# A change to a kernel

A Trainium2 kernel in raw Bass. Each change is traced through the code before it is run; then its result is given, and at the end why.

## The inputs

From the reference program:

~~~python
D_MODEL = 1024
BATCH = 1
SEQ = 1024
DEPTH = 2
CHUNK = 64
N_MEM = 256
Q_BLOCK = 128
RMS_EPS = 1e-6
S5_WIDTH = 512
S5_GROUP = 16
S5_GROUPS = S5_WIDTH // S5_GROUP
S5_STATE = 64
S5_DT_MIN = 1e-3
S5_DT_MAX = 1e-1
MLA_HEADS = 8
MLA_NOPE = 64
MLA_ROPE = 32
MLA_QK = MLA_NOPE + MLA_ROPE
MLA_V = 64
MLA_WIDTH = MLA_HEADS * MLA_V
MLA_Q_LORA = 256
MLA_KV_LORA = 128
ROPE_BASE = 10000.0
M2_INNER = 2 * D_MODEL
M2_HEADDIM = 64
M2_HEADS = M2_INNER // M2_HEADDIM
M2_GROUPS = 4
M2_STATE = 128
M2_CONV = 4
M2_CHUNK = 128
M2_CONV_DIM = M2_INNER + 2 * M2_GROUPS * M2_STATE
M2_DT_MIN = 1e-3
M2_DT_MAX = 1e-1
MEM_HEADS = 4
MEM_HD = 128
MEM_WIDTH = MEM_HEADS * MEM_HD
N_EVEN = (DEPTH + 1) // 2
N_ODD = DEPTH // 2
EVEN_SPLITS = (S5_WIDTH, S5_WIDTH, MLA_Q_LORA, MLA_KV_LORA, MLA_ROPE, MLA_WIDTH, MEM_WIDTH, MEM_WIDTH)
EVEN_IN = sum(EVEN_SPLITS)
EVEN_OUT = S5_WIDTH + MLA_WIDTH + MEM_WIDTH
ODD_SPLITS = (M2_INNER, M2_CONV_DIM, M2_HEADS, MEM_WIDTH, MEM_WIDTH)
~~~

The reference program's inputs, by name, type and shape:

~~~text
x: float32 [1, 1024, 1024]
mem: float32 [1, 256, 1024]
positions: int32 [1, 1024]
norm_g: float32 [2, 1024]
mem_norm_g: float32 [2, 1024]
mem_w_kv: float32 [2, 1024, 1024]
mem_q_norm_g: float32 [2, 128]
mem_k_norm_g: float32 [2, 128]
ev_w_in: float32 [1, 1024, 2976]
ev_w_out: float32 [1, 1536, 1024]
s5_a_re: float32 [1, 32, 64]
s5_a_im: float32 [1, 32, 64]
s5_log_dt: float32 [1, 32]
s5_b_re: float32 [1, 32, 64, 16]
s5_b_im: float32 [1, 32, 64, 16]
s5_c_re: float32 [1, 32, 16, 64]
s5_c_im: float32 [1, 32, 16, 64]
s5_d: float32 [1, 512]
s5_glu_w: float32 [1, 512, 512]
s5_glu_b: float32 [1, 512]
mla_q_a_norm_g: float32 [1, 256]
mla_w_uq: float32 [1, 256, 768]
mla_kv_a_norm_g: float32 [1, 128]
mla_w_ukv: float32 [1, 128, 1024]
mla_q_norm_g: float32 [1, 96]
mla_k_norm_g: float32 [1, 96]
od_w_in: float32 [1, 1024, 6176]
od_w_out: float32 [1, 2560, 1024]
m2_conv_w: float32 [1, 4, 3072]
m2_conv_b: float32 [1, 3072]
m2_dt_bias: float32 [1, 32]
m2_a_log: float32 [1, 32]
m2_d: float32 [1, 32]
m2_norm_g: float32 [1, 2048]
~~~

## The kernel

This version passes the check below. Parts that the changes do not touch are left out, as marked.

~~~python
import math
from contextlib import ExitStack
import concourse.bass as bass
import numpy as np
from concourse import mybir
F32 = mybir.dt.float32
F32R = mybir.dt.float32r
I32 = mybir.dt.int32
ALU = mybir.AluOpType
ACT = mybir.ActivationFunctionType
X = mybir.AxisListType.X
P = 128
D = 1024
S = 1024
TT = S // P
KD = D // P
NM = 256
MT = NM // P
# ... lines 19 to 27 left out
QL, KL_ = 256, 128
HEADS, HD, GRP, NS, CONV = 32, 64, 4, 128, 4
INNER = 2048
HG = HEADS // GRP
GW = INNER // GRP
AH, AD = 4, 128
EV = dict(u=0, za=512, cq=1024, ckv=1280, kr=1408, zb=1440, qm=1952, zm=2464)
OD = dict(z=0, xs=2048, b=4096, c=4608, dt=5120, qm=5152, zm=5664)
NSLOT = 3
TWO_PI = 2 * math.pi
PI_A = 6.28125
PI_B = float(np.float32(np.round((TWO_PI - PI_A) * 2.0**21) / 2.0**21))
PI_C = float(np.float32(TWO_PI - PI_A - PI_B))
MAGIC = 1.5 * 2.0**23
PI_LOW = 3.1415925
SMALL = [
    ("ident", 128), ("tri", 128), ("iota", 128), ("ones", 1), ("sgn", 1), ("nsgn", 1), ("qag", 2), ("kvag", 1),
    ("s5d", 4), ("glub", 4), ("mqg", 2), ("mkg", 2), ("convw", 96), ("convb", 24),
]
class Plan:
    def __init__(self):
        self.n = 0
        self.base = {}
        self.units = []
        self.unit_last = {}
        self.gate_last = {}
        self.att = {}
        for layer in range(2):
            self.jobs(("mT", layer), MT)
            for i, name in enumerate(KV_UNITS):
# ... lines 58 to 68 stand in the diff
                self.jobs(("qss", layer, half), 1)
                self.attention(("mem", layer, half))
                if layer and not half:
                    self.jobs(("cs",), 1)
                self.unit((layer, f"om{half}"), TT)
            if layer == 0:
                self.unit((0, "u0"), 2)
                self.unit((0, "u1"), 2)
                for q in range(NQ):
                    self.jobs(("s5", q), 5)
                    self.unit((0, S5_UNITS[q]), 2)
                    self.jobs(("s5y", q), 1)
                self.unit((0, "zb0"), 2)
                self.jobs(("krT",), 1)
                self.unit((0, "zb1"), 2)
                self.jobs(("glu",), NQ)
                self.jobs(("lss",), 1)
                for half in range(2):
                    self.unit((0, f"oa{half}"), TT)
                for p in range(4):
                    if p == 0:
                        self.jobs(("qkv", 0), TT)
                        self.jobs(("qkT", 0), 4)
                    self.attention(("mla", p))
                    if p % 2:
                        self.unit((0, f"ob{p // 2}"), TT)
# ... lines 95 to 101 stand in the diff
                        self.unit_of_jobs((1, f"xs{g}{n}"), self.base["x", g, 2 * n + 1])
                    for n in range(2):
                        self.unit_of_gates((1, f"z{g}{n}"), 8 * g + 4 * n + 3)
                    self.jobs(("R", g, 0), 1)
                    self.jobs(("CB0", g), 1)
                    for c in range(TT):
                        self.jobs(("Y", g, c), 1)
                        if c < TT - 1:
                            self.jobs(("R", g, c + 1), 1)
                        self.jobs(("SC", g, c), 1)
                    if g < GRP - 1:
                        self.unit((1, f"bc{g + 1}"), 2)
                    for half in range(2):
                        self.jobs(("yT", g, half), TT // 2)
                        self.unit((1, f"oc{g}{half}"), TT)
    def jobs(self, key, count):
        self.base[key] = self.n
        self.n += count
    def unit(self, key, count):
        self.base[key] = self.n
        self.n += count
        self.unit_last[len(self.units)] = self.n - 1
        self.units.append(key)
    def qkv(self, p, t):
        return self.att["mla", p - 1, "QKV", t] if p else self.base["qkv", 0] + t
    def qkt(self, p, n):
        return self.att["mla", p - 1, "QKT", n] if p else self.base["qkT", 0] + n
    def unit_of_jobs(self, key, last):
        self.unit_last[len(self.units)] = last
# ... lines 131 to 142 left out
Z_BEFORE = 4
Z_AFTER = (2, 1, 2, 1, 2, 1, 2, 1)
def z_jobs_after(c):
    n0 = Z_BEFORE + sum(Z_AFTER[:c])
# ... lines 147 to 168 left out
def build(nc, a, out):
    plan = Plan()
    J = plan.base
    UNIT = {key: n for n, key in enumerate(plan.units)}
    with ExitStack() as ctx:
# ... lines 174 to 181 left out
        RAW = at("RAW", 96 * KB, [UE])
# ... lines 183 to 185 left out
        def scr(name, kb, shape, dt=F32):
            return at(name, SCR + int(kb * KB), shape, dt)
# ... lines 188 to 233 left out
        MEM = scr("MEM", 16, [MT, D])
# ... lines 235 to 237 left out
        KM = scr("KM", 44, [MT, AH * AD])
        KSQ = scr("KSQ", 48, [MT, AH * AD])
        VM = scr("VM", 52, [MT, AH * AD])
        KTM = scr("KTM", 56, [AH, NM])
        k_ss = scr("k_ss", 60, [MT * AH])
        k_rs = scr("k_rs", 60.5, [MT * AH])
# ... lines 244 to 249 left out
        PTM = [scr(f"PTM{i}", 42 + i, [MT, P]) for i in range(2)]
        YM = [scr(f"YM{i}", 44 + i, [2 * AD]) for i in range(2)]
# ... lines 252 to 299 left out
        ANG = scr("ANG", 58, [TT, HR])
        ANG2 = scr("ANG2", 58.5, [TT, HR])
        ANG3 = scr("ANG3", 59, [TT, HR])
        POS = scr("POS", 59.5, [TT], I32)
        POSF = scr("POSF", 59.5 + 0.03125, [TT])
        INV = scr("INV", 59.5625, [HR])
        krss = scr("krss", 59.75, [TT])
        lss = scr("lss", 60, [2, TT])
        rsq = scr("rsq", 60.125, [TT])
        rskv = scr("rskv", 60.25, [TT])
        GQB = scr("GQB", 60.5, [QK])
        GKB = scr("GKB", 61, [QK])
        YL = [scr(f"YL{i}", 62 + 0.5 * i, [P]) for i in range(2)]
        QR = at("QR", 0 * KB, [TT, 2, QK])
        KN = at("KN", 6 * KB, [TT, 2, NOPE])
        VL = [at("VL0", 10 * KB, [TT, 2, VD]), scr("VL1", 12, [TT, 2, VD])]
        SQ = at("SQ", 14 * KB, [TT, 2, QK])
        KF = at("KF", 20 * KB, [TT, 2, QK])
        RT = at("RT", 26 * KB, [TT, 2, HR])
        RT2 = at("RT2", 27 * KB, [TT, 2, HR])
        QT = at("QT", 28 * KB, [2, S])
        KT = at("KT", 36 * KB, [2, S])
        PL = [at(f"PL{i}", (44 + 4 * i) * KB, [S]) for i in range(2)]
        PTL = [at(f"PTL{i}", (52 + 4 * i) * KB, [TT, P]) for i in range(2)]
        QKS = scr("QKS", 61.5, [2, TT * 2])
        KRT = scr("KRT", 44, [S])
        YBh = scr("YBh", 44, [S], F32R)
        YBl = scr("YBl", 48, [S], F32R)
        YBh2 = at("YBh2", 60 * KB, [S], F32R)
        YBl2 = scr("YBl2", 52, [S], F32R)
# ... lines 330 to 336 stand in the diff
        CT = scr("CT", 36, [S])
        BM = scr("BM", 40, [TT, P])
        MD = scr("MD", 44, [HG, P])
        etot = scr("etot", 48, [TT, HEADS])
        ecs = scr("ecs", 49, [TT, HEADS])
        wst = scr("wst", 50, [TT, HEADS])
        XD = scr("XD", 51, [GW])
        XW = scr("XW", 53, [GW])
        HS = scr("HS", 55, [GW])
        T1 = scr("T1", 57, [GW])
        T2 = scr("T2", 59, [GW])
        CBM = scr("CBM", 61, [P])
        ycs = scr("ycs", 61.5, [TT])
        ycr = scr("ycr", 61.625, [TT])
        GNB = scr("GNB", 62, [GW])
        YCh = scr("YCh", 32, [2, S], F32R)
        YCl = scr("YCl", 40, [2, S], F32R)
        DTT = scr("DTT", 60, [S])
        DTA = scr("DTA", 46, [TT, HEADS])
        DTB = scr("DTB", 47, [TT, HEADS])
        DTC = scr("DTC", 51, [TT, HEADS])
        DTD = scr("DTD", 48, [TT, HEADS])
        ABC = scr("ABC", 49, [HEADS])
        DBB = scr("DBB", 49.25, [HEADS])
        PS = ctx.enter_context(nc.psum_tensor("PS", [P, NSLOT + 1, 1024], F32))
        def slot(j):
            return PS[:, j % NSLOT, :]
        def sem(name):
            return ctx.enter_context(nc.semaphore(name))
# ... lines 366 to 395 left out
        km_ready = sem("km_ready")
# ... lines 397 to 439 left out
        pe_sees, act_sees, pool_sees, dve_sees, sp_sees = (Sees() for _ in range(5))
        att_index = {}
        for key in plan.att:
# ... lines 443 to 449 left out
        def _(pe):
# ... lines 451 to 453 left out
            def unit_begin(key):
                pe.wait_ge(w_lo, pe_sees(w_lo))
                u = UNIT[key] % 2
# ... lines 457 to 499 left out
            def transposes(j, sources):
                acquire(j)
                for i, src in enumerate(sources):
                    n = src.shape[1]
                    ins = pe.transpose(slot(j)[0:n, i * P:i * P + P], src, ident)
                ins.then_inc(filled(j), 1)
            def attention(key, qt, kt, v, p_sb, pt_sb, y_sb, nk, kdim, vd):
                A = att_index[key]
                for step in range(2 * TT + 5):
                    for what, i in attention_steps(step, key):
# ... lines 510 to 537 left out
                        else:
                            pe.wait_ge(yn_ready, pe_sees(yn_ready))
# ... lines 540 to 548 left out
                                WUKV[:, p * 256:(p + 1) * 256], start=True, stop=True)
                ins.then_inc(filled(j), 1)
            def qkt_turn(p, n):
                if n == 0:
                    pe.wait_ge(qk_final, pe_sees(qk_final))
                src = QR if n < 2 else KF
                transposes(plan.qkt(p, n),
                           [src[:, t, h, :] for t in range(4 * (n % 2), 4 * (n % 2) + 4) for h in range(2)])
            def narrow_feature(j, w, c0, n, width):
                wv = [x[:, 0:KD * width].rearrange("p (k n) -> p k n", k=KD) for x in w]
                acquire(j)
                for half in range(2):
                    for k in range(KD):
                        for c, (p, q) in enumerate(TRI3):
                            ins = pe.matmul(slot(j)[0:n, half * 512:half * 512 + 512], wv[p][:, k, c0:c0 + n],
                                            (XTh, XTl)[q][:, k, half * 512:half * 512 + 512],
                                            start=(k == 0 and c == 0), stop=(k == KD - 1 and c == 2))
                ins.then_inc(filled(j), 1)
            def narrow_turn(j, src, n):
                acquire(j)
                for t in range(TT):
                    ins = pe.transpose(slot(j)[:, t * n:t * n + n], src[0:n, t * P:t * P + P], ident[0:n, 0:n])
                ins.then_inc(filled(j), 1)
            def mem_part(layer):
                for t in range(MT):
                    pe.wait_ge(xs_ready, pe_sees(xs_ready))
                    transposes(J["mT", layer] + t, [XS[t % 2][:, k * P:k * P + P] for k in range(KD)])
                pe.wait_ge(*drained(J["mT", layer] + MT - 1))
                for i, name in enumerate(KV_UNITS):
                    unit_token((layer, name), tiles=MT, xt=(MTh, MTl), per=MT)
# ... lines 579 to 592 stand in the diff
                    unit_token((layer, f"zm{half}"))
                    j = J["qss", layer, half]
                    acquire(j)
                    pe.wait_ge(qsq_ready, pe_sees(qsq_ready))
                    for t in range(TT):
                        for h in range(2):
                            ins = pe.matmul(slot(j)[:, 2 * t + h:2 * t + h + 1], QSQ[:, h, t * P:t * P + P],
                                            small["ones"], start=True, stop=True)
                    ins.then_inc(filled(j), 1)
                    pe.wait_ge(*drained(J["kT", layer]))
                    pe.wait_ge(*drained(J[layer, "v1"]))
                    pe.wait_ge(*drained(J[layer, f"q{half}"] + 1))
                    attention(("mem", layer, half), lambda h: QTM[:, h, :],
                              lambda h: KTM[:, 2 * half + h, :],
                              lambda b, h: VM[:, b, (2 * half + h) * AD:(2 * half + h + 1) * AD],
                              PM, PTM, YM, lambda t: MT, P, AD)
                    if layer and not half:
                        j = J["cs",]
                        pe.wait_ge(dt_ready, pe_sees(dt_ready))
                        acquire(j)
                        dflat = dav[:, :, :].rearrange("p t h -> p (t h)")
                        pe.matmul(slot(j)[:, 0:TT * HEADS], tri, dflat, start=True, stop=True)
                        pe.matmul(slot(j)[:, 512:512 + TT * HEADS], small["ones"].to_broadcast([P, P]), dflat,
                                  start=True, stop=True).then_inc(filled(j), 1)
                    pe.wait_ge(*drained(plan.att["mem", layer, half, "TR", TT - 1]))
                    unit_out((layer, f"om{half}"), [(YTMh[:, f, :], YTMl[:, f, :]) for f in range(2)])
            pe.wait_ge(consts_in, pe_sees(consts_in, 16))
            mem_part(0)
            unit_feature((0, "u0"))
            unit_feature((0, "u1"))
            for q in range(NQ):
                j = J["s5", q]
                pe.wait_ge(g_ready, pe_sees(g_ready))
# ... lines 626 to 638 left out
                pe.wait_ge(u_in, pe_sees(u_in, 16 * L))
# ... lines 640 to 651 left out
                pe.wait_ge(rin_ready, pe_sees(rin_ready))
# ... lines 653 to 662 left out
            pe.wait_ge(krt_ready, pe_sees(krt_ready))
            narrow_turn(J["krT",], KRT, ROPE)
            unit_token((0, "zb1"))
            for _ in range(NQ):
                pe.wait_ge(gelu_done, pe_sees(gelu_done))
            pe.wait_ge(glu_in, pe_sees(glu_in, 16))
# ... lines 669 to 679 left out
            pe.wait_ge(lsq_ready, pe_sees(lsq_ready))
# ... lines 681 to 687 left out
            for half in range(2):
                for _ in range(2):
                    pe.wait_ge(ya_ready, pe_sees(ya_ready))
                unit_out((0, f"oa{half}"), [(YAh[:, 2 * half + f, :], YAl[:, 2 * half + f, :]) for f in range(2)])
            pe.wait_ge(wq_ready, pe_sees(wq_ready))
            for t in range(TT):
                qkv_product(0, t)
            for n in range(4):
                qkt_turn(0, n)
            for p in range(4):
                for n in range(1, 4):
                    pe.wait_ge(*drained(plan.qkt(p, n)))
                attention(("mla", p), lambda h: QT[:, h, :], lambda h: KT[:, h, :],
                          lambda b, h: VL[p % 2][:, b, h, :], PL, PTL, YL, lambda t: t + 1, QK, VD)
                if p % 2:
                    pe.wait_ge(*drained(plan.att["mla", p, "TR", TT - 1]))
                    unit_out((0, f"ob{p // 2}"), [(YTBh[f][:, :], YTBl[f][:, :]) for f in range(2)])
            mem_part(1)
            unit_feature((1, "bc0"))
            def x_job(g, f):
                j = J["x", g, f]
                acquire(j)
                for half in range(2):
                    for k in range(KD):
                        for c, (p, q) in enumerate(TRI3):
                            ins = pe.matmul(slot(j)[:, half * 512:half * 512 + 512],
                                            wv[p][:, k, (f % 2) * P:(f % 2) * P + P],
                                            (XTh, XTl)[q][:, k, half * 512:half * 512 + 512],
                                            start=(k == 0 and c == 0), stop=(k == KD - 1 and c == 2))
# ... lines 717 to 723 stand in the diff
            def z_tile(g, n):
                unit, t = n // TT, n % TT
                m = 8 * g + n // 2
                if n % TT == 0:
                    pe.wait_ge(w_lo, pe_sees(w_lo))
                if n % 2 == 0 and m >= 2:
                    pe.wait_ge(z_free[m % 2], m // 2)
                w = UNIT[1, f"z{g}{unit}"] % 2
                o = PS[:, NSLOT, (m % 2) * 512 + (n % 2) * UC:(m % 2) * 512 + (n % 2 + 1) * UC]
                wz = [x[w][:, :].rearrange("p (k n) -> p k n", k=KD) for x in (Wh, Wl)]
                for k in range(KD):
                    for c, (p, q) in enumerate(TRI3):
                        ins = pe.matmul(o, (XTh, XTl)[p][:, k, t * P:t * P + P], wz[q][:, k, :],
                                        start=(k == 0 and c == 0), stop=(k == KD - 1 and c == 2))
                if n % 2:
                    ins.then_inc(z_full[m % 2], 1)
            def decay_sums(g, c):
                j = J["R", g, c]
                acquire(j)
                for i in range(HG):
                    hh = g * HG + i
                    ins = pe.matmul(slot(j)[:, i * P:i * P + P],
                                    dav[:, c, hh:hh + 1].to_broadcast([P, P]), tri, start=True, stop=True)
                ins.then_inc(filled(j), 1)
            def cb(o, c):
                return pe.matmul(o, BT[:, c * P:c * P + P], CT[:, c * P:c * P + P], start=True, stop=True)
            for g in range(GRP):
                pe.wait_ge(w_lo, pe_sees(w_lo))
                u = UNIT[1, f"xs{g}0"] % 2
                wv = [x[u][:, :].rearrange("p (k n) -> p k n", k=KD) for x in (Wh, Wl)]
# ... lines 754 to 769 stand in the diff
                decay_sums(g, 0)
                acquire(J["CB0", g])
                cb(slot(J["CB0", g])[:, 512:640], 0).then_inc(filled(J["CB0", g]), 1)
                pe.wait_ge(*drained(J["cT", g, 0]))
                for c in range(TT):
                    j = J["Y", g, c]
                    acquire(j)
                    if c == 0:
                        pe.wait_ge(hs_ready, pe_sees(hs_ready))
                    else:
                        pe.wait_ge(*drained(J["SC", g, c - 1]))
                    pe.matmul(slot(j)[:, 512:1024], CT[:, c * P:c * P + P], HS[:, :], start=True, stop=True)
                    if c < TT - 1:
                        decay_sums(g, c + 1)
                    pe.wait_ge(xd_ready, pe_sees(xd_ready))
                    pe.wait_ge(m_ready, pe_sees(m_ready))
                    for i in range(HG):
                        ins = pe.matmul(slot(j)[:, i * HD:i * HD + HD], MD[:, i, :], XD[:, i * HD:i * HD + HD],
                                        start=True, stop=True)
                    ins.then_inc(filled(j), 1)
                    j = J["SC", g, c]
                    acquire(j)
                    pe.wait_ge(xw_ready, pe_sees(xw_ready))
                    ins = pe.matmul(slot(j)[:, 0:GW], BM[:, c, :], XW[:, :], start=True, stop=True)
                    if c < TT - 1:
                        ins = cb(slot(j)[:, 512:640], c + 1)
                    ins.then_inc(filled(j), 1)
                    for _ in range(Z_AFTER[c]):
                        z_tile(g, zn)
                        zn += 1
                if g < GRP - 1:
                    unit_feature((1, f"bc{g + 1}"))
                for half in range(2):
                    for tp in range(TT // 2):
                        if half == 0:
                            pe.wait_ge(yc_ready, pe_sees(yc_ready, 2))
# ... lines 806 to 811 left out
        def _(act):
# ... lines 813 to 825 left out
            def begin(key):
                split(UNIT[key] + 1)
# ... lines 828 to 830 left out
            def hi(j, dst, src):
                act.wait_ge(*full(j))
                f(dst, src, ACT.Copy).then_inc(hi_ready, 1)
# ... lines 834 to 872 left out
                            qkv_out(key[1] + 1, i)
                        elif what == "QKT" and i < 2:
                            qt_out(key[1] + 1, i)
                        elif what == "TR":
                            j = plan.att[key + ("TR", i)]
                            hi(j, hi_dst(i), slot(j)[:, 0:nf * P].rearrange("p (f n) -> p f n", f=nf))
            def mem_part(layer):
                act.wait_ge(norm_in, act_sees(norm_in, 48))
                for t in range(MT):
                    act_link(f(JUNK[:, :], MEM[:, t, :], ACT.Square, accum_out=ss_m[:, t:t + 1]))
                f(trash[:, 0:1], ss_m[:, 0:1], ACT.Copy).then_inc(squares, 1)
                root(rs_m[:, 0:MT])
                for t in range(MT):
                    j = J["mT", layer] + t
                    hi(j, MTh[:, :, t * P:t * P + P], slot(j).rearrange("p (k n) -> p k n", k=KD))
                begin((layer, "k0"))
                x_squares(layer)
                for i, name in enumerate(KV_UNITS):
                    dst, half, key = (KM, VM)[i // 2], i % 2, (layer, name)
                    if i:
                        begin(key)
                    act.wait_ge(*full(J[key]))
                    f(dst[:, :, half * UC:half * UC + UC],
                      slot(J[key])[:, 0:MT * UC].rearrange("p (m n) -> p m n", m=MT), ACT.Copy
                      ).then_inc(emptied(J[key]), 1)
                    for t in (2 * i, 2 * i + 1):
                        j = J["xT", layer, t]
                        hi(j, XTh[:, :, t * P:t * P + P], slot(j).rearrange("p (k n) -> p k n", k=KD))
                root(k_rs[:, :])
# ... lines 902 to 907 stand in the diff
                    begin(key)
                    for h in range(2):
                        act.wait_ge(*full(J[key] + h))
                        f(QTM[:, h, :], slot(J[key] + h), ACT.Copy).then_inc(emptied(J[key] + h), 1)
                    if layer and not half:
                        act.wait_ge(dtp_in, act_sees(dtp_in, 48))
                        f(ABC[:, :], ABC[:, :], ACT.Exp)
                        act.wait_ge(dt_in, act_sees(dt_in))
                        f(DTC[:, :, :], DTB[:, :, :], ACT.Exp, scale=-1.0).then_inc(dt_exp, 1)
                        act.wait_ge(dt_one, act_sees(dt_one))
                        f(DTD[:, :, :], DTB[:, :, :], ACT.Ln).then_inc(dt_ln, 1)
                    key = (layer, f"zm{half}")
                    begin(key)
                    for h in range(2):
                        act.wait_ge(*full(J[key] + h))
                        f(ZM[:, 4 * h:4 * h + 4, :].rearrange("p t n -> p (t n)"), slot(J[key] + h),
                               ACT.Silu).then_inc(emptied(J[key] + h), 1)
                    act.wait_ge(*drained(J["qss", layer, half]))
                    f(sc_q[:, :, :], sc_q[:, :, :], ACT.Sqrt).then_inc(root_ready, 1)
                    attention(("mem", layer, half), PM, lambda t: MT,
                              lambda t: YTMh[:, :, t * P:t * P + P], 2, PTM)
                    if layer and not half:
                        act.wait_ge(cs_ready, act_sees(cs_ready))
                        f(ecs[:, :, :], cs[:, :, :], ACT.Exp)
                        f(etot[:, :, :], DTA[:, :, :], ACT.Exp)
                        f(DTC[:, :, :], DTB[:, :, :], ACT.Exp).then_inc(decay_ready, 1)
                    begin((layer, f"om{half}"))
            def trig(s_arg, c_arg, s, c, sign=1.0):
                act.wait_ge(ang_ready, act_sees(ang_ready))
# ... lines 937 to 1027 left out
            glu_hi(NQ - 1)
            act.wait_ge(*drained(J["lss",]))
            f(lss[:, :, :], lss[:, :, :], ACT.Sqrt).then_inc(root_ready, 1)
            act.wait_ge(rs_ready, act_sees(rs_ready))
            begin((0, "oa1"))
            for t in range(TT):
                qkv_out(0, t)
            root(QKS[:, :, :])
            for n in range(2):
                qt_out(0, n)
            for p in range(4):
                attention(("mla", p), PL, lambda t: t + 1,
                          lambda t: YTBh[p % 2][:, t * P:t * P + P].unsqueeze(1), 1, PTL)
                if p % 2:
                    begin((0, f"ob{p // 2}"))
            mem_part(1)
            def raw(g, n):
                if n in (0, 2, 4):
                    begin((1, f"bc{g}" if n == 0 else f"xs{g}{n // 2 - 1}"))
                j = J[1, f"bc{g}"] + n if n < 2 else J["x", g, n - 2]
                act.wait_ge(*full(j))
                f(XR[n % 2][:, CONV - 1:], slot(j), ACT.Copy).then_inc(emptied(j), 1)
            def z_out(g, m):
                act.wait_ge(z_full[m % 2], (8 * g + m) // 2 + 1)
                half, t = m // 4, 2 * (m % 4)
                f(ZC[:, t:t + 2, half * UC:half * UC + UC],
                  PS[:, NSLOT, (m % 2) * 512:(m % 2) * 512 + 512].rearrange("p (t n) -> p t n", t=2),
                  ACT.Copy).then_inc(z_free[m % 2], 1)
            raw(0, 0)
            raw(0, 1)
# ... lines 1058 to 1064 stand in the diff
                begin((1, f"z{g}0"))
                act.wait_ge(*full(J["cT", g, 4]))
                for m in range(Z_BEFORE // 2):
                    z_out(g, m)
                act.wait_ge(diff_ready, act_sees(diff_ready))
                f(MD[:, :, :], MD[:, :, :], ACT.Exp).then_inc(seg_ready, 1)
                for c in range(TT):
                    if c < TT - 1:
                        act.wait_ge(diff_ready, act_sees(diff_ready))
                        f(MD[:, :, :], MD[:, :, :], ACT.Exp).then_inc(seg_ready, 1)
                    for m in z_jobs_after(c):
                        z_out(g, m)
                    if c == 4:
                        begin((1, f"z{g}1"))
                for half in range(2):
                    zc = ZC[:, 4 * half:4 * half + 4, :]
                    if half == 0:
                        act.wait_ge(z_free[0], (8 * g + 8) // 2)
                        act.wait_ge(z_free[1], (8 * g + 8) // 2)
                    f(zc, zc, ACT.Silu).then_inc(zg_ready, 1)
                for t in range(TT):
                    act.wait_ge(gate_ready, act_sees(gate_ready))
                    act_link(f(XD[:, :], XM[:, t, :], ACT.Square, accum_out=ycs[:, t:t + 1]))
                f(trash[:, 0:1], ycs[:, 0:1], ACT.Copy).then_inc(gate_ss, 1)
                root(ycr[:, :])
                if g < GRP - 1:
                    raw(g + 1, 0)
                    raw(g + 1, 1)
                for half in range(2):
                    for tp in range(TT // 2):
# ... lines 1095 to 1099 left out
        def _(pool):
# ... lines 1101 to 1139 left out
            def splits(upto):
                nonlocal done
                last = min(UNIT[upto] + 1, len(plan.units) - 1)
# ... lines 1143 to 1176 left out
            for g in range(GRP):
                splits((1, f"z{g}0"))
                pool.wait_ge(*drained(J["cT", g, 4]))
# ... lines 1180 to 1194 left out
        def _(dve):
# ... lines 1196 to 1203 left out
            def lo(j, dst, hi_part, src):
                dve.wait_ge(hi_ready, dve_sees(hi_ready))
                tt(dst, src, hi_part.bitcast(F32), ALU.subtract).then_inc(emptied(j), 1)
# ... lines 1207 to 1210 left out
            def normed(src, t, rs, gain, before):
                if before is not None:
                    dve.wait_ge(*full(before))
                dve.scalar_tensor_tensor(XS[t % 2][:, :], src[:, t, :], rs[:, t:t + 1], gain[:, :],
# ... lines 1215 to 1312 left out
            def mem_part(layer):
                dve.wait_ge(norm_in, dve_sees(norm_in, 48))
                dve.wait_ge(squares, dve_sees(squares))
                rroot(rs_m[:, 0:MT], ss_m[:, 0:MT], D)
                jm = [J["mT", layer] + t for t in range(MT)]
                jx = [J["xT", layer, t] for t in range(TT)]
                for t in range(MT):
                    normed(MEM, t, rs_m, GBM, None)
                for t in range(MT):
# ... lines 1322 to 1333 left out
                step(tt(KSQ[:, :, :], KM[:, :, :], KM[:, :, :]))
                step(dve.reduce_sum(k_ss[:, :].rearrange("p (m h) -> p m h", m=MT),
                                    KSQ[:, :, :].rearrange("p m (h n) -> p m h n", h=AH), X))
                rroot(k_rs[:, :], k_ss[:, :], AD)
                km = KM[:, :, :].rearrange("p m (h n) -> p (m h) n", h=AH)
                tt(km, km, k_rs[:, :].unsqueeze(2).to_broadcast([P, MT * AH, AD])).then_inc(km_ready, 1)
                step(tt(gqk[:, :], small["mqg"][:, layer:layer + 1], small["mkg"][:, layer:layer + 1]))
                j = J["kT", layer]
                dve.wait_ge(*full(j))
                ts(KTM[:, :, :].rearrange("p h n -> p (h n)"), slot(j), gqk[:, 0:1], ALU.mult).then_inc(emptied(j), 1)
                for half in range(2):
# ... lines 1345 to 1348 left out
                    ts(sc_q[:, :, :].rearrange("p t h -> p (t h)"), slot(j)[:, 0:2 * TT], 1.0 / AD,
# ... lines 1350 to 1352 left out
                    scales(sc_q[:, :, :], AD ** -0.5)
                    dve.wait_ge(*drained(J[layer, f"zm{half}"] + 1))
                    attention(("mem", layer, half), PTM, YM, lambda t: ZM[:, t, :], lambda t: MT,
                              lambda t: YTMl[:, :, t * P:t * P + P], lambda t: YTMh[:, :, t * P:t * P + P],
                              2, AD, False)
# ... lines 1358 to 1506 left out
                glu_lo(i - 1)
            glu_lo(NQ - 1)
            j = J["lss",]
            dve.wait_ge(*full(j))
            ts(lss[:, 0, :], slot(j)[:, 0:TT], 1.0 / QL, ALU.mult, EPS, ALU.add)
            ts(lss[:, 1, :], slot(j)[:, TT:2 * TT], 1.0 / KL_, ALU.mult, EPS, ALU.add).then_inc(emptied(j), 1)
            dve.wait_ge(root_ready, dve_sees(root_ready))
            step(dve.reciprocal(rsq[:, :], lss[:, 0, :]))
            dve.reciprocal(rskv[:, :], lss[:, 1, :]).then_inc(rs_ready, 1)
            dve.wait_ge(h_in, dve_sees(h_in, 16 * TT))
            for half in range(2):
                add_h((0, f"oa{half}"))
            head_scales(0)
            for n in range(2, 4):
                kt_out(0, n)
            for p in range(4):
                scales(QKS[:, 0, :].rearrange("p (t h) -> p t h", h=2), QK ** -0.5)
                attention(("mla", p), PTL, YL, lambda t: ZB[:, t, p * P:p * P + P], lambda t: t + 1,
                          lambda t: YTBl[p % 2][:, t * P:t * P + P].unsqueeze(1),
                          lambda t: YTBh[p % 2][:, t * P:t * P + P].unsqueeze(1), 1, VD, True)
                if p % 2:
                    add_h((0, f"ob{p // 2}"))
            mem_part(1)
            for x in XR:
                step(dve.memset(x[:, 0:CONV - 1], 0.0))
            for g in range(GRP):
                def turned(i):
                    j = J["cT", g, i]
                    dve.wait_ge(*full(j))
                    dst = BM[:, :, :] if i == 0 else XM[:, :, (i - 1) * P:i * P]
# ... lines 1537 to 1549 stand in the diff
                        ins = dve.scalar_tensor_tensor(dst[:, :], x[:, k:k + S], w[:, k:k + 1], dst[:, :],
                                                       ALU.mult, ALU.add)
# ... lines 1552 to 1559 stand in the diff
                    return v.unsqueeze(2).to_broadcast([P, HG, n])
                def heads(v):
                    return v.rearrange("p (h n) -> p h n", h=HG)
                def differences(c):
                    j = J["R", g, c]
                    csb = per_head(cs[:, c, hs], P)
                    dve.wait_ge(*full(j))
                    tt(MD[:, :, :], heads(slot(j)), csb, ALU.min).then_inc(emptied(j), 1)
                    dve.wait_ge(*drained(j))
                    tt(MD[:, :, :], MD[:, :, :], csb, ALU.subtract).then_inc(diff_ready, 1)
                def masked(c):
                    dve.wait_ge(seg_ready, dve_sees(seg_ready))
                    tt(MD[:, :, :], MD[:, :, :], CBM[:, :].unsqueeze(1).to_broadcast([P, HG, P])).then_inc(m_ready, 1)
                differences(0)
                j = J["CB0", g]
                dve.wait_ge(*full(j))
                tt(CBM[:, :], slot(j)[:, 512:640], tri).then_inc(emptied(j), 1)
                dve.wait_ge(*drained(j))
                masked(0)
                for c in range(TT):
                    j = J["Y", g, c]
                    dve.wait_ge(*full(j))
                    if c < TT - 1:
                        differences(c + 1)
                    step(tt(heads(T1[:, :]), heads(slot(j)[:, 512:1024]), per_head(ecs[:, c, hs], HD)))
                    tt(T1[:, :], T1[:, :], slot(j)[:, 0:512], ALU.add).then_inc(emptied(j), 1)
                    dve.wait_ge(*drained(j))
                    dve.wait_ge(t2_ready, dve_sees(t2_ready))
                    step(tt(XM[:, c, :], T1[:, :], T2[:, :], ALU.add))
                    step(tt(heads(HS[:, :]), heads(HS[:, :]), per_head(etot[:, c, hs], HD)))
# ... lines 1590 to 1619 left out
        def _(sp):
            loaded = 0
            def load(n):
                if n:
                    sp.wait_ge(w_lo, sp_sees(w_lo))
                src, k = unit_source(plan.units[n], a)
                m = int(np.prod(src.shape[1:]))
                dst = RAW[:, 0:k * m].rearrange("p (k n) -> p k n", k=k)
                for i in range(2):
                    if len(src.shape) == 3:
                        sp.dma_start(dst[:, :, i * P:i * P + P],
                                                 src[:, i].rearrange("(k p) n -> p k n", p=P)).then_inc(raw_in, 16)
                    else:
                        ks = slice(i * k // 2, (i + 1) * k // 2)
                        sp.dma_start(dst[:, ks], src.rearrange("(k p) n -> p k n", p=P)[:, ks]).then_inc(raw_in, 16)
            def loads(upto):
                nonlocal loaded
                while loaded <= min(upto, len(plan.units) - 1):
                    load(loaded)
                    loaded += 1
# ... lines 1640 to 1647 left out
            loads(0)
            for t in range(TT):
                sp.dma_start(H[:, t, :], a["x"][t * P:t * P + P, :]).then_inc(x_in[t], 16)
            loads(UNIT[0, "om0"] + 2)
            loads(UNIT[0, "om1"] + 1)
# ... lines 1653 to 1657 left out
            loads(UNIT[0, "u1"])
            for t in range(TT):
                sp.dma_start(a["h_bounce"][t * P:t * P + P, :], H[:, t, :]).then_inc(h_out, 16)
            loads(UNIT[0, "za0"])
# ... lines 1662 to 1671 left out
            for q in range(NQ):
                yb = a["y_bounce"][q].rearrange("(g c) (s k) -> s c g k", c=SC, s=L)
                loads(UNIT[0, S5_UNITS[q]] + 1)
                sp.wait_ge(*drained(J["s5y", q]))
                for s in range(L):
                    sp.dma_start(yb[s], YB[s * SC:s * SC + SC, :, :]).then_inc(ym_out, 16)
                if q < NQ - 1:
                    load_u(q + 1)
                else:
                    sp.wait_ge(krt_ready, sp_sees(krt_ready))
                sp.wait_ge(ym_out, sp_sees(ym_out, 16 * L))
                sp.dma_start(YIN[:, :], a["y_bounce"][q]).then_inc(ym_in, 16)
            sp.dma_start(POS[:, :], a["pos"]).then_inc(rope_in, 16)
            sp.dma_start(INV[:, :], row("rope_inv", 0, HR)).then_inc(rope_in, 16)
            sp.dma_start(GQB[:, :], row("mla_q_norm_g", 0, QK)).then_inc(rope_in, 16)
            sp.dma_start(GKB[:, :], row("mla_k_norm_g", 0, QK)).then_inc(rope_in, 16)
            sp.dma_start(GW_[:, :, :], a["s5_glu_w"].rearrange("(k p) n -> p k n", p=P)).then_inc(glu_in, 16)
            loads(UNIT[0, "zb1"])
            sp.wait_ge(h_out, sp_sees(h_out, 16 * TT))
            sp.wait_ge(cq_ready, sp_sees(cq_ready))
            for _ in range(NQ):
                sp.wait_ge(pre_gelu, sp_sees(pre_gelu))
            for t in range(NQ, TT):
                sp.dma_start(H[:, t, :], a["h_bounce"][t * P:t * P + P, :]).then_inc(h_in, 16)
            loads(UNIT[0, "oa1"])
            for t in range(NQ):
                sp.wait_ge(glu_sig, sp_sees(glu_sig))
                sp.dma_start(H[:, t, :], a["h_bounce"][t * P:t * P + P, :]).then_inc(h_in, 16)
            sp.dma_start(WUQ[:, :, :], a["mla_w_uq"].rearrange("(k p) n -> p k n", p=P)).then_inc(mla_in, 16)
            sp.dma_start(WUKV[:, :], a["mla_w_ukv"]).then_inc(mla_in, 16)
            loads(UNIT[0, "ob1"])
            sp.wait_ge(*drained(plan.att["mla", 3, "TR", TT - 1]))
            norm_loads(1)
            loads(UNIT[1, "dt"])
            sp.wait_ge(*full(J["kT", 1]))
            sp.dma_start(DBB[:, :], row("m2_dt_bias", 0, HEADS)).then_inc(dtp_in, 16)
            sp.dma_start(ABC[:, :], row("m2_a_log", 0, HEADS)).then_inc(dtp_in, 16)
            sp.dma_start(dskip[:, :], row("m2_d", 0, HEADS)).then_inc(dtp_in, 16)
            loads(UNIT[1, "bc0"])
            sp.wait_ge(*drained(J[1, "om1"] + TT - 1))
            for g in range(GRP):
                sp.dma_start(GNB[:, :], row("m2_norm_g", g * GW, GW)).then_inc(gn_in, 16)
                loads(UNIT[1, f"oc{g}0"] + 2)
                if g < GRP - 1:
                    sp.wait_ge(*full(J["yT", g, 0]))
            for t in range(TT):
                sp.wait_ge(*drained(J[1, f"oc{GRP - 1}1"] + t))
                sp.dma_start(out[t * P:t * P + P, :], H[:, t, :]).then_inc(out_done, 16)
            sp.wait_ge(out_done, sp_sees(out_done, 16 * TT))
def unit_cols(key):
    return {"ckv": 160, "dt": HEADS}.get(key[1])
def unit_source(key, a):
    layer, name = key
    w_in, w_out = (a["ev_w_in"], a["ev_w_out"]) if layer == 0 else (a["od_w_in"], a["od_w_out"])
    w_kv = a["mem_w_kv"][layer]
    at = EV if layer == 0 else OD
    n = int(name[-1]) if name[-1].isdigit() else 0
    def cols(w, c, m=UC):
        return w[:, c:c + m], KD
    def rows(r):
        return w_out[r + UC * n:r + UC * (n + 1), :], UC // P
    if name[0] in "kv":
        return cols(w_kv, (512 if name[0] == "v" else 0) + UC * n)
    if name in ("q0", "q1"):
        return cols(w_in, at["qm"] + UC * n)
    if name in ("zm0", "zm1"):
# ... lines 1738 to 1808 left out
~~~

## The check

Each version is built for the chip and then run in the instruction-level simulator with its race detector on. The run must end, and the outputs must be finite and agree with the reference within bounds. A version can fail by a data race, a semaphore race, a deadlock, NaN or inf, wrong values, a read of memory that it has not written, or a refusal by the build. The simulator fills memory that was never written with NaN and refuses most reads of bytes that still belong to an earlier tile.

## Change 1, to the kernel above

~~~diff
--- before.py
+++ after.py
@@ -58,11 +58,12 @@
                 self.unit((layer, name), 1)
                 for t in (2 * i, 2 * i + 1):
                     self.jobs(("xT", layer, t), 1)
-            self.jobs(("kT", layer), 1)
             if layer:
                 self.unit((1, "dt"), 1)
             for half in range(2):
                 self.unit((layer, f"q{half}"), 2)
+                if not half:
+                    self.jobs(("kT", layer), 1)
                 if layer and not half:
                     self.jobs(("dtT",), 1)
                 self.unit((layer, f"zm{half}"), 2)
@@ -95,7 +96,7 @@
             else:
                 self.unit((1, "bc0"), 2)
                 for g in range(GRP):
-                    for key in (("x", 0), ("x", 1), ("cT", 0), ("cT", 1), ("x", 2), ("cT", 2), ("x", 3),
+                    for key in (("x", 0), ("x", 1), ("cT", 0), ("x", 2), ("cT", 1), ("x", 3), ("cT", 2),
                                 ("cT", 3), ("cT", 4)):
                         self.jobs((key[0], g, key[1]), 1)
                     for n in range(2):
@@ -330,7 +331,7 @@
         YTBh = [YBh, YBh2]
         YTBl = [YBl, YBl2]
         XR = [scr(f"XR{i}", 4.125 * i, [CONV - 1 + S]) for i in range(2)]
-        XC = scr("XC", 8.25, [S])
+        XC = [scr("XC0", 8.25, [S]), scr("XC1", 44, [S])]
         ZC = scr("ZC", 0, [TT, GW])
         XM = scr("XM", 16, [TT, GW])
         BT = scr("BT", 32, [S])
@@ -579,14 +580,16 @@
                     for t in (2 * i, 2 * i + 1):
                         pe.wait_ge(xs_ready, pe_sees(xs_ready))
                         transposes(J["xT", layer, t], [XS[t % 2][:, k * P:k * P + P] for k in range(KD)])
-                pe.wait_ge(km_ready, pe_sees(km_ready))
-                transposes(J["kT", layer], [KM[:, m, h * AD:h * AD + AD] for h in range(AH) for m in range(MT)])
                 pe.wait_ge(*drained(J["xT", layer, TT - 1]))
                 if layer:
                     w, j = unit_begin((1, "dt"))
                     narrow_feature(j, w, 0, HEADS, HEADS)
                 for half in range(2):
                     unit_feature((layer, f"q{half}"))
+                    if not half:
+                        pe.wait_ge(km_ready, pe_sees(km_ready))
+                        transposes(J["kT", layer],
+                                   [KM[:, m, h * AD:h * AD + AD] for h in range(AH) for m in range(MT)])
                     if layer and not half:
                         pe.wait_ge(*drained(J[1, "dt"]))
                         narrow_turn(J["dtT",], DTT, HEADS)
@@ -717,7 +720,7 @@
                 ins.then_inc(filled(j), 1)
             def turn(g, i):
                 pe.wait_ge(xc_ready, xc_seen(g, i))
-                src = BT if i == 0 else XC
+                src = BT if i == 0 else XC[(i - 1) % 2]
                 transposes(J["cT", g, i], [src[:, t * P:t * P + P] for t in range(TT)])
             def xc_seen(g, i):
                 return 6 * g + (1 if i == 0 else i + 2)
@@ -754,16 +757,17 @@
                 x_job(g, 0)
                 x_job(g, 1)
                 turn(g, 0)
-                turn(g, 1)
                 pe.wait_ge(w_lo, pe_sees(w_lo))
                 u = UNIT[1, f"xs{g}1"] % 2
                 wv = [x[u][:, :].rearrange("p (k n) -> p k n", k=KD) for x in (Wh, Wl)]
                 x_job(g, 2)
+                turn(g, 1)
+                x_job(g, 3)
                 turn(g, 2)
-                x_job(g, 3)
-                turn(g, 3)
                 zn = 0
                 while zn < Z_BEFORE:
+                    if zn == Z_BEFORE // 2:
+                        turn(g, 3)
                     z_tile(g, zn)
                     zn += 1
                 turn(g, 4)
@@ -902,6 +906,7 @@
                 if layer:
                     begin((1, "dt"))
                     act.wait_ge(*full(J[1, "dt"]))
+                    act.wait_ge(km_ready, 2)
                     f(DTT[0:HEADS, :], slot(J[1, "dt"])[0:HEADS, :], ACT.Copy).then_inc(emptied(J[1, "dt"]), 1)
                 for half in range(2):
                     key = (layer, f"q{half}")
@@ -1058,7 +1063,7 @@
             for g in range(GRP):
                 for n in range(6):
                     act.wait_ge(conv_done, act_sees(conv_done))
-                    dst = (BT, CT, XC)[min(n, 2)]
+                    dst = (BT, CT, XC[n % 2])[min(n, 2)]
                     f(dst[:, :], dst[:, :], ACT.Silu).then_inc(xc_ready, 1)
                     if n + 2 < 6:
                         raw(g, n + 2)
@@ -1537,13 +1542,11 @@
                     dve.tensor_copy(dst, slot(j).rearrange("p (t n) -> p t n", t=TT)).then_inc(emptied(j), 1)
                 for n in range(6):
                     tile = (16 + g, 20 + g, 4 * g, 4 * g + 1, 4 * g + 2, 4 * g + 3)[n]
-                    dst = (BT, CT, XC)[min(n, 2)]
+                    dst = (BT, CT, XC[n % 2])[min(n, 2)]
                     x = XR[n % 2]
                     dve.wait_ge(*drained(J[1, f"bc{g}"] + n if n < 2 else J["x", g, n - 2]))
-                    if n == 3:
-                        turned(0)
-                    if n > 2:
-                        turned(n - 2)
+                    if n > 3:
+                        turned(n - 3)
                     w = small["convw"][:, CONV * tile:CONV * tile + CONV]
                     step(ts(dst[:, :], x[:, 0:S], w[:, 0:1], ALU.mult, small["convb"][:, tile:tile + 1], ALU.add))
                     for k in range(1, CONV):
@@ -1552,8 +1555,11 @@
                         if k < CONV - 1:
                             step(ins)
                     ins.then_inc(conv_done, 1)
+                    if n == 3:
+                        turned(0)
                 dve.memset(HS[:, :], 0.0).then_inc(hs_ready, 1)
                 dve.wait_ge(hs_ready, dve_sees(hs_ready))
+                turned(3)
                 turned(4)
                 hs = slice(g * HG, g * HG + HG)
                 def per_head(v, n):
~~~

### Trace

1. Hunks in order, altered objects only.
- Plan, `mem` section: job `("kT", layer)` moves from before unit `(1,"dt")` to after unit `q0`, so slots `j % NSLOT` shift.
- Plan, odd layer: order becomes x0, x1, cT0, x2, cT1, x3, cT2, cT3, cT4.
- `XC` becomes two buffers, `XC0` at scr 8.25 and `XC1` at scr 44, 4 KiB each.
- PE `mem_part`: the `km_ready` wait and the kT transposes move after `unit_feature((layer,"q0"))`.
- PE `turn`: source is `XC[(i - 1) % 2]`.
- PE group loop: turns are delayed by one; turn 3 sits among the z tiles.
- ACT: new `act.wait_ge(km_ready, 2)` before the DTT copy.
- ACT: Silu target is `XC[n % 2]`.
- DVE: conv target is `XC[n % 2]`; `turned(n - 3)` for n > 3, `turned(0)` after n == 3, `turned(3)` and `turned(4)` after the loop.
- No hunk touches the SP stream.

2. Does PE issue jobs in plan order? Layer 1: xT7, dt, q0 (two jobs), kT, dtT, zm0. PE code: `narrow_feature` for dt, `unit_feature` q0, kT, then `narrow_turn` dtT. These agree. Layer 0: xT7, q0a, q0b, kT, zm0, also in agreement. In layer 0, kT shares its slot with xT7, whose drain PE already awaits with `pe.wait_ge(*drained(J["xT", layer, TT - 1]))`. In layer 1, kT shares its slot with dt, drained by the ACT copy into DTT. So far the numbering is sound.

3. Why the new ACT wait? DTT is scr 60 to 64 KiB; `k_ss` is at 60 and `k_rs` at 60.5. DVE reads `k_rs` in `tt(km, km, k_rs...).then_inc(km_ready, 1)`. Formerly kT's wait on PE stood before dt and ordered the copy after that read. Now the ACT wait does it. One increment comes per layer, so 2 is reached only by layer 1's multiply, and both increments come from DVE in order. ACT has already issued `root(k_rs[:, :])`, which DVE's `rroot` needs, so this wait forms no circle by itself. It closes.

4. Which other users of KM relied on kT's old place? KM is 44 to 48; DTA at 46 and DTB at 47 lie inside it. The printed user of dtT's result comes after PE's `narrow_turn`, which still follows kT on PE, and matmuls complete in program order according to the Trainium skill's TensorE page. The YM buffers at 44 and 45 belong to the attention, after `pe.wait_ge(*drained(J["kT", layer]))`. The address of QTM is left out, so an overlap between ACT's QTM copy and KM cannot be settled here.

5. Who else waits on kT? DVE has `dve.wait_ge(*full(j))` for KTM. PE waits for kT drained before the attention. SP also waits:
`loads(UNIT[1, "dt"])`
`sp.wait_ge(*full(J["kT", 1]))`
then the DBB, ABC and dskip transfers, then `loads(UNIT[1, "bc0"])`.
The question is whether kT can now fill before SP passes that line.

6. Unit indices for layer 1: the KV units come first, then `self.unit((1, "dt"), 1)`, then `self.unit((layer, "q0"), 2)` in the half loop. So `UNIT[1,"q0"] = UNIT[1,"dt"] + 1`. `while loaded <= min(upto, len(plan.units) - 1)` with upto = `UNIT[1,"dt"]` stops after loading dt itself. Earlier printed calls reach only `UNIT[0,"ob1"]`; none uses an offset that reaches past it into layer 1's q0. The body of `norm_loads` is left out; nothing printed gives it a weight load. Unit q0 is thus first loaded by `loads(UNIT[1, "bc0"])`, after the wait on kT.

7. PE side: dt is consumed, then `unit_feature((1,"q0"))`. Its weights come through Wh/Wl, and each printed unit start waits on `w_lo`, as in `unit_begin`: `pe.wait_ge(w_lo, pe_sees(w_lo))`. The body of `unit_feature` is left out, but q0's weights must be split from RAW, which SP's `dma_start(dst...)...then_inc(raw_in, 16)` fills for that unit. Without the load there is no split and no `w_lo` step for q0. PE stops before kT's `transposes`.

8. The circle: SP waits for `full(J["kT", 1])`; kT stands behind q0 on PE's in-order stream; q0 needs its weight split; the split needs SP's load of q0; SP issues that only after its kT wait. ACT is caught too: `begin((1, "dt"))` calls `split(UNIT[key] + 1)`, which asks for q0, so the DTT copy that drains dt, and hence kT's slot, may not run either. In the old order kT stood before dt and q0 on PE, needing only KM, so SP's wait was satisfied. No schedule escapes the circle, since each link is a wait or the program order of one engine.

9. Is layer 0 held up the same way? SP there runs `loads(UNIT[0, "om0"] + 2)` with no printed wait on kT, so q0 of layer 0 loads, and kT follows. DVE at `full(kT)` has already emptied the xT slots, so q0a and q0b can acquire theirs. Layer 0 passes this point and the run reaches layer 1.

10. Remaining changes, briefly: the group loop. x2 takes x0's slot, emptied by `raw(g, 2)`. cT1 takes x1's, emptied by `raw(g, 3)`. x3 takes cT0's, emptied by `turned(0)` after conv n = 3, which needs only x1. cT2 takes x2's, cT3 takes cT1's (emptied at n = 4), cT4 takes x3's. No circle there.
XC reuse: conv 4 rewrites XC0 after `turned(1)` has seen cT1 full; conv 5 rewrites XC1 after `turned(2)`. Parity holds: n = 2 writes XC0 and i = 1 reads XC[0]; n = 5 writes XC1 and i = 4 reads XC[1].
XC1 shares 44 to 48 with MD (8 × 128 × 4 = 4096 bytes). MD's first write, `differences(0)`, follows `turned(4)`, which waits for the last transpose of XC1. In the next group, conv 3 follows the Y waits of the last chunk, which cover MD's matmul reads.

11. Weighing: the odd-layer rework is consistent on the printed lines, and the DTT hazard is covered. Moving kT behind q0 leaves SP's `sp.wait_ge(*full(J["kT", 1]))` ahead of the load of q0, a certain circle of waits at the start of layer 1. A race over the unseen QTM address is only possible and lacks evidence. The forecast is a hang in layer 1's memory part: SP, PE and ACT stand still, with DVE waiting for kT.

Verdict before the run: it deadlocks (chance of passing: 4 in 100).

### Result

The version deadlocked.

~~~text
DeadlockException: Deadlock detected!
simulate(): machine quiescent with 18 timeline(s) still parked — deadlock:
  core 0 I-12166: parked on SemWait { wait: SyncWait { sync_type: semaphore, id: 114, ant_name: Some("raw_in"), wait_mode: sem_ge_imm, wait_value: Some(896), wait_reg: None }, receive_overhead_ns: 4 }
  core 0 I-12979: parked on SemWait { wait: SyncWait { sync_type: semaphore, id: 141, ant_name: Some("w_hi"), wait_mode: sem_ge_imm, wait_value: Some(28), wait_reg: None }, receive_overhead_ns: 35 }
  core 0 I-15226: parked on SemWait { wait: SyncWait { sync_type: semaphore, id: 105, ant_name: Some("slot_full1"), wait_mode: sem_ge_imm, wait_value: Some(142), wait_reg: None }, receive_overhead_ns: 7 }
[cut]
~~~

## Trying a fix

Steps 6 to 8 found it. `raw_in` 896 is 28 units of 32 and `w_hi` 28 fits that unit, likely layer 1's `q0`; `slot_full1` 142 is likely `kT`. The rest is cut. SP needs only `KSQ` (48 to 52) read before `ABC` and `DBB` land: `km_ready` 2.

~~~diff
--- before.py
+++ after.py
@@ -1710,5 +1710,5 @@
             norm_loads(1)
             loads(UNIT[1, "dt"])
-            sp.wait_ge(*full(J["kT", 1]))
+            sp.wait_ge(km_ready, 2)
             sp.dma_start(DBB[:, :], row("m2_dt_bias", 0, HEADS)).then_inc(dtp_in, 16)
             sp.dma_start(ABC[:, :], row("m2_a_log", 0, HEADS)).then_inc(dtp_in, 16)
~~~

The second `km_ready` step needs no weights of `q0`: DVE reaches it after the `xT` jobs and the root of `k_rs`, so SP goes on to load `q0`. It follows the `reduce_sum` that reads `KSQ`, and no later increment exists to race. The address of `dskip` and that of `QTM` are not printed, so an overlap with `KM` or another late reader could show. The reworked group loop has not run yet; its printed waits close. Chance of passing: 83 in 100.

The patched version passed the check.

The run confirms that waiting for `km_ready` lets layer 1 through and bears out the reworked group loop; the patched version was not run on a chip. The patch cures the circle without undoing a hunk and adds no order: the three transfers no longer wait for `kT`. "SP needs only `KSQ`" was a guess as to `dskip`, whose address is not printed, and "after the `xT` jobs" leans on left-out lines.

## Why change 1 failed

The rule comes from the code: each engine's stream runs in order, so SP may not wait for a job that stands behind work needing a load that SP issues later.

In the kernel before the change, kT preceded dt on PE and needed KM and a free PSUM slot, but no load that SP issues after its wait.

A chip would hang too: these are real semaphore waits, and the hang page of the Trainium skill names unsatisfiable waits as a cause.

The trace in hindsight. Steps 5 to 8 decided it. One reason in step 9 is off: q0a comes three jobs after v1 and takes v1's slot, which ACT empties, not an xT slot that DVE empties; only q0b takes an xT slot, and the conclusion stands. Step 8's "needing only KM" also leaves out the PSUM slot that `transposes` acquires. Steps 6, 7 and 8 leaned on the left-out bodies of `norm_loads`, `unit_feature` and ACT's `split`; the message fits their reading, and bears out step 9's claim that layer 0 gets through. The doubt in step 4 about QTM over KM, and the slot and XC1 orders of steps 2 and 10, are settled as far as the check goes by the patched version, which keeps all those lines. The trace named no second fault beyond that doubt.

To carry over. When a job moves later on one engine's queue, list every wait on that job on the other queues, and check that nothing the job now stands behind is supplied after such a wait, such as a weight load on the DMA-issuing queue.
